# A change to a kernel

A Trainium2 kernel in raw Bass. Each change is traced through the code before it is run; then its result is given, and at the end why.

## The inputs

From the reference program:

~~~python
D_MODEL = 1024
BATCH = 1
SEQ = 512
DEPTH = 2
N_MEM = 256
EPS = 1e-6
SC_WIDTH = D_MODEL // 2
SC_GROUPS = 8
CONV_K = 3
POOL_WIDTH = D_MODEL // 2
POOL_WINDOWS = (2, 4, 8, 16)
POOL_GROUP = POOL_WIDTH // len(POOL_WINDOWS)
EVEN_IN = 3 * SC_WIDTH + POOL_WIDTH
EVEN_MIX = SC_WIDTH + POOL_WIDTH
ML_HEADS = 4
ML_HEAD_DIM = 128
ML_WIDTH = ML_HEADS * ML_HEAD_DIM
ML_CHUNK = 64
MLA_HEADS = 8
QK_NOPE = 64
QK_ROPE = 32
V_DIM = 64
Q_LORA = 384
KV_LORA = 256
MLA_WIDTH = MLA_HEADS * V_DIM
Q_BLOCK = 128
ROPE_THETA = 10000.0
ODD_SIZES = (ML_WIDTH, ML_WIDTH, ML_WIDTH, ML_WIDTH, 2 * ML_HEADS, Q_LORA, KV_LORA, QK_ROPE)
ODD_SPLIT = tuple(int(v) for v in np.cumsum(ODD_SIZES)[:-1])
ODD_IN = sum(ODD_SIZES)
ODD_MIX = ML_WIDTH + MLA_WIDTH
XA_HEADS = 4
XA_HEAD_DIM = 128
XA_WIDTH = XA_HEADS * XA_HEAD_DIM
FFN_HIDDEN = ((8 * D_MODEL + 3 * 256 - 1) // (3 * 256)) * 256
N_EVEN = (DEPTH + 1) // 2
N_ODD = DEPTH // 2
D_MIX = D_MODEL
N_DIRS = 2
DN_HEADS = 4
DN_DK = 128
def setup_inputs(seed=0):
    out = dict(first_inputs(seed))
    for name, value in second_inputs(seed + 1).items():
        if name != "x":
            out[name + "_2"] = value
    return out
def setup_inputs(seed=0):
    import zlib
    import numpy as np
    out = dict(_drawn_inputs(seed))
    spreads = {}
    factors = {'norm_xattn_g': 4.639,
     'mem_norm_g': 3.179,
     'od_q_norm_g': 8.0,
     'od_kv_norm_g': 6.548,
     'ffn1_norm_2': 3.444,
     'dn_norm_2': 19.439,
     'hy_f_freq_2': 8.0,
     'hy_norm_2': 13.217,
     'ffn2_norm_2': 5.882,
     'final_norm_2': 8.42}
    for name, (base, spread) in spreads.items():
        noise = np.random.default_rng([zlib.crc32(name.encode()), seed]).standard_normal(out[name].shape)
        drawn = base * np.exp(spread * noise) if base else spread * noise
        out[name] = __import__('jax').numpy.asarray(drawn.astype(out[name].dtype))
    for name, factor in factors.items():
        out[name] = (out[name] * factor).astype(out[name].dtype)
    return out
~~~

## The kernel

This version passes the check below. Parts that the changes do not touch are left out, as marked.

~~~python
from contextlib import ExitStack
import numpy as np
import concourse.bass as bass
from concourse import mybir
ALU = mybir.AluOpType
ACT = mybir.ActivationFunctionType
AX = mybir.AxisListType
F32 = mybir.dt.float32
F32R = mybir.dt.float32r
P = 128
S = 512
TC = S // P
D = 1024
KD = D // P
M_MEM = 256
# ... lines 16 to 18 left out
TILES = 16
EVEN_ORDER = [3, 2, 1, 0]
# ... lines 21 to 29 left out
    def __init__(self, kind, name="", gain="", src="", dest="", out="", chunks=0, n=0, c0=0, d0=0, k0=0,
                 nb=0, kc=0, upb=1, bpu=1, scale=1.0, layer=0, step=0, half=False, whole=False, first=0, hold=False):
        self.kind, self.name = kind, name
        self.gain = gain
        self.src, self.c0 = src, c0
        self.dest, self.d0 = dest, d0
# ... lines 36 to 39 left out
        self.nb, self.kc, self.upb, self.bpu = nb, kc, upb, bpu
        self.layer, self.step = layer, step
# ... lines 42 to 49 left out
def linear(name, nblocks, kc, upb=1, bpu=1, out="fm", **kw):
# ... lines 51 to 63 left out
def schedule():
    stages = []
# ... lines 66 to 100 left out
    for st in stages:
        st.reader = reader
        if st.kind == "norm" and st.src == "X":
            reader = st
        st.plain = plain
        st.late = st.kind == "norm" and st.src == "X"
        st.fused = st.gain == "ffn1n0"
        st.own, st.early, st.turned = st.n, 0, 0
        plain += st.kind == "latent"
        if st.kind in ("norm", "rms"):
# ... lines 111 to 117 left out
        st.opens = st.kind == "linear" and prev is not None and prev.late
# ... lines 119 to 122 left out
        elif st.kind not in ("silu_qk", "rope", "net", "prep"):
# ... lines 124 to 126 left out
        st.next_unit = u
        st.u0, st.b0, st.h0, st.nrm, st.ffn = u, b, h, norms, ffns
        st.sq0, st.su0, st.sa0 = squared, summed, added
        st.paired = st.kind in ("norm", "rms") and st.src in ("X", "HY")
        st.alone = st.late and st.own == st.n
        st.nth = seen.get(st.kind, 0)
# ... lines 133 to 156 left out
    for n, st in enumerate(hyenas):
        st.nrm_hy = n
        joined = stages[stages.index(st) + 1]
        joined.joins = st
        st.joined_by = joined
    for st in stages:
        st.n_blocks = b
        st.last = st.kind == "linear" and st.u0 + st.nu == u
# ... lines 165 to 169 left out
def units_plain(w, kc=None):
    kc = w.shape[0] // P
# ... lines 172 to 182 left out
def pack_weights(t, stages):
    even = [c * P for c in EVEN_ORDER]
    units = []
    for st in stages:
# ... lines 187 to 314 left out
def hyena_constants():
# ... lines 316 to 320 left out
    feats = np.concatenate([t, np.cos(ang), -np.sin(ang)], 1).astype(f32)
# ... lines 322 to 337 left out
def const_columns():
# ... lines 339 to 345 left out
    rot = np.zeros((P, P), np.float32)
# ... lines 347 to 359 left out
def build(nc, wall, xT, memT, params, consts, pos, poolw, params2, consts2, feats, decays, mats, filters, out):
    stages, n_units = schedule()
# ... lines 362 to 366 left out
    with ctx:
# ... lines 368 to 384 left out
        def sem(name):
            return ctx.enter_context(nc.semaphore(name))
# ... lines 387 to 392 left out
        RAW = [place(f"RAW{i}", [P, TILES * P]) for i in range(2)]
        WH = [place(f"WH{i}", [P, TILES * P], F32R) for i in range(2)]
        WL = [place(f"WL{i}", [P, TILES * P], F32R) for i in range(2)]
        mem_at = top[0]
        MEM = place("MEM", [P, KD, M_MEM])
        PAR = place("PAR", [P, n_par])
        CON = place("CON", [P, n_const])
        ONES = place("ONES", [P, P])
        EPSC = place("EPSC", [P, 1])
        T = place("T", [P, 2, S])
        SQ = place("SQ", [P, 2, S])
# ... lines 404 to 423 left out
        EV_S = put("EV_S", [P, 2, S])
        EV_PD = put("EV_PD", [P, 4, S])
        POOLW = put("POOLW", [P, 4, P])
        MSQ = put("MSQ", [P, KD, M_MEM])
        put = arena(low)
        XQ = put("XQ", [P, XH, S])
# ... lines 430 to 435 left out
        OZ = put("OZ", [P, 18, S])
        MV = put("MV", [P, TC, S])
        QM = put("QM", [96, 8, S])
        KM = put("KM", [96, 8, S])
        VM = put("VM", [P, TC, S])
        LSQ = place("LSQ", [P, 2, S], at=low + 4 * S * (18 + 4 + 8))
        MPT = OZ[:, 0:5, :].rearrange("p a b -> p (a b)")
        QR = put("QR", [P, 2, S])
        MP = place("MP", [P, TC, S], at=put.at[0] - 4 * 2 * S)
        MS = place("MS", [P, 3, TC], at=put.at[0] + 4 * 2 * S)
        COS = place("COS", [P, S], at=put.at[0])
        SIN = place("SIN", [P, S], at=put.at[0] + 4 * S)
# ... lines 448 to 459 left out
        POSI = place("POSI", [P, S], mybir.dt.int32, at=low)
        ANG = place("ANG", [P, 4, S], at=low + 4 * S)
        DEST = {"XQ": XQ, "OZ": OZ, "MV": MV, "QM": QM, "KM": KM, "VM": VM, "QR": QR}
# ... lines 463 to 465 left out
        rot = CON[:, ccol["rot"][0]:ccol["rot"][0] + P]
# ... lines 467 to 475 left out
        ACC = ctx.enter_context(nc.psum_tensor("ACC", [P, 4, S], F32))
        MIX = ctx.enter_context(nc.psum_tensor("MIX", [P, 4, S], F32))
# ... lines 478 to 483 left out
        fin_var = sem("fin_var")
# ... lines 485 to 491 stand in the diff
        unit_done = sem("unit_done")
        block_done = sem("block_done")
# ... lines 494 to 521 left out
        mem_dve = sem("mem_dve")
# ... lines 523 to 533 stand in the diff
        ma_exp = sem("ma_exp")
# ... lines 535 to 548 left out
        ml_ssq = sem("ml_ssq")
# ... lines 550 to 556 stand in the diff
        dn_sq = sem("dn_sq")
# ... lines 558 to 593 left out
        dn_upd = sem("dn_upd")
# ... lines 595 to 601 stand in the diff
        hy_arg = sem("hy_arg")
        hy_sin = sem("hy_sin")
# ... lines 604 to 611 stand in the diff
        kf_fd = sem("kf_fd")
# ... lines 613 to 627 left out
        def periods(eng, st, body):
            n = -(-st.nb // (2 * st.bpu))
            lo = 1 if st.opens else 0
# ... lines 631 to 637 stand in the diff
                for i in range(lo, hi):
                    body(i)
            for i in range(max(hi, lo), n):
# ... lines 641 to 648 left out
        def in_period(st, i):
            per = 2 * st.bpu
            return range(min(per, st.nb - i * per) if isinstance(i, int) else per)
        hyena_out = [st for st in stages if st.joins]
        latent = [st for st in stages if st.kind == "latent"][0]
        def unit_of(st, i, j):
# ... lines 655 to 660 stand in the diff
            return MIX[:, 2, :] if h < 3 else ACC[:, 3 if after_cells % 2 == 0 else 0, :]
        def bank_order(st, n):
            turned = n % 2 and hyena_out[st.layer].b0 % 2
            return (2, 3, 0, 1) if turned else (0, 1, 2, 3)
        def causal_scores(h):
            one, two = 2 * (h % 2), 2 * (h % 2) + 1
# ... lines 667 to 669 left out
        def done_after(st, i, j):
            n, add = unit_of(st, i, (j // st.bpu + 1) * st.upb)
            return n + add
        pcol2, n_par2 = param2_columns()
        ccol2, cvals2 = const2_columns()
        PAR2 = place("PAR2", [P, n_par2], at=mem_at)
        CON2 = place("CON2", [P, cvals2.shape[1]], at=mem_at + (4 * n_par2 + 31) // 32 * 32)
# ... lines 677 to 694 left out
        WMLP = put("WMLP", [64, 192])
# ... lines 696 to 726 left out
        WF = place("WF", [P, 2, 2, S], at=x_at)
        DEC = place("DEC", [P, 4, S], at=x_at + 4 * 4 * S)
# ... lines 729 to 738 left out
        FEAT = place("FEAT", [33, S], at=(nc.sbuf_usable_end - 4 * S) // 32 * 32)
# ... lines 740 to 745 left out
        def _(sp):
            sp.dma_start(PAR[:], params).then_inc(par_landed, 16)
            sp.dma_start(RAW[0][:, 0:8 * P], wall[0:1, :, 0:8 * P]).then_inc(half_landed, 16)
            sp.dma_start(X[:, 0:2, :], xT[:, 0:2, :]).then_inc(x_landed[0], 16)
            sp.dma_start(RAW[0][:, 8 * P:], wall[0:1, :, 8 * P:]).then_inc(w_landed[0], 16)
            sp.dma_start(X[:, 2:4, :], xT[:, 2:4, :]).then_inc(x_landed[1], 16)
            sp.dma_start(X[:, 4:8, :], xT[:, 4:8, :]).then_inc(x_landed[2], 16)
            def load(st, i, j):
                n, add = unit_of(st, i, j)
                if isinstance(i, int) and n + add == 0:
                    return
# ... lines 757 to 768 stand in the diff
                    L = st.layer
                    for h in range(4):
                        sp.wait_ge(dn_at, 4 * L + h + 1)
# ... lines 772 to 776 left out
                    sp.wait_ge(blocks_sent, 512 * (L + 1))
                    sp.dma_start(BG[0:64], blocks_in[0:64]).then_inc(blocks_landed, 16)
                    sp.dma_start(BA[64:128], blocks_in[64:128]).then_inc(blocks_landed, 16)
                    sp.wait_ge(blocks_solved, L + 1)
                    sp.dma_start(blocks_out, BX[:]).then_inc(solved_sent, 16)
                    sp.wait_ge(solved_sent, 16 * (L + 1))
                    sp.wait_ge(dn_zero, 3 * L + 3)
                    for p in range(2):
                        for b in range(4):
                            rows = slice(32 * b, 32 * b + 32)
                            for d, dst in ((0, XI), (1, XIT)):
                                src = blocks_out.rearrange("(d b p m) r x -> d b p r m x", d=2, b=4, p=2)[d, b, p]
                                sp.dma_start(dst[rows, d, 8 * p:8 * p + 8, rows], src).then_inc(solved_landed[p], 16)
                if st.kind == "hyena":
                    sp.wait_ge(kf_k, 2 * st.layer + 2)
                if st.kind == "linear":
                    periods(sp, st, lambda i: [load(st, i, j) for j in range(len(in_period(st, i)) * st.upb // st.bpu)])
            for k in range(KD // 2):
                sp.wait_ge(out_ready, k + 1)
                sp.dma_start(out[:, 2 * k:2 * k + 2, :], X[:, 2 * k:2 * k + 2, :]).then_inc(out_done, 16)
            sp.wait_ge(out_done, 16 * KD // 2)
        @block.gpsimd
        def _(pool):
# ... lines 800 to 815 stand in the diff
                    pool.dma_start(FWK[:].rearrange("p a b c d -> p (a b c d)"), mats[:, 0:2048]).then_inc(kf_fwd, 16)
# ... lines 817 to 845 left out
# ... lines 846 to 863 stand in the diff
                    pool.tensor_scalar(WF[64:P, :, 1, :], WF[64:P, :, 0, :], -1.0, None, ALU.mult).then_inc(kf_grown, 1)
        @block.tensor
        def _(pe):
# ... lines 867 to 870 left out
            def keep_clock(bank, n):
                for _ in range(n):
                    pe.matmul(bank[:, 0:P], ONES[:], ONES[:], start=True, stop=True)
            def pe_linear(st):
# ... lines 875 to 877 left out
                def period(i):
# ... lines 879 to 886 left out
                    for j in in_period(st, i):
                        b = i * bpp + (st.b0 + j)
                        pair = (st.b0 + j) % 2
                        first_block = st.opens and isinstance(i, int) and i == j == 0
# ... lines 891 to 896 stand in the diff
                            slot = n % 2
                            first_unit = isinstance(i, int) and n + add == 0
                            if first_unit:
                                pe.wait_ge(half_lo, 1)
                            else:
                                pe.wait_ge(w_lo, n + add + 1)
# ... lines 903 to 947 left out
                            if j % st.bpu == st.bpu - 1:
                                last.then_inc(unit_done, 1)
                        if st.name == "od_rest" and (i, j) == (1, 0):
# ... lines 951 to 956 stand in the diff
# ... lines 957 to 1039 left out
            def pe_norm(st):
# ... lines 1041 to 1047 stand in the diff
                    sum_paired(st)
# ... lines 1049 to 1073 left out
            def memory_scale():
# ... lines 1075 to 1081 stand in the diff
                        pooled_group(at, g)
            def pooled_group(at, g):
                pe.wait_ge(pooled, at + 1)
                pe.matmul(MIX[:, g, :], POOLW[:, g, :], EV_PD[:, at, :], start=True, stop=True).then_inc(pool_ready, 1)
            def pe_xattn(st):
                o = st.nth * XH
                def scores(h):
                    if h < 2:
                        pe.wait_ge(block_done, st.b0 - 1 + h)
                    if h >= 2:
                        pe.wait_ge(xs_exp, o + h - 1)
                    for tc in range(TC):
                        dst = ACC[:, 2 * (h % 2):2 * (h % 2) + 2, :].rearrange("p a (b n) -> p (a b) n", b=2)[:, tc]
# ... lines 1095 to 1428 left out
                signal_spectrum(1, 0, (0, 1)).then_inc(hy_sp, 1)
# ... lines 1430 to 1436 stand in the diff
                    rhs, rows = T[0:64, 1, :], 64
                pe.matmul(MIX[0:64, 1, :], WMLP[0:rows, 64 * st.step:64 * st.step + 64], rhs, start=True, stop=True)\
                    .then_inc(hy_lin, 1)
            def pe_hyena(st):
# ... lines 1441 to 1471 left out
                inverse(2 * L)
# ... lines 1473 to 1489 stand in the diff
                        n = P * (tc + 1)
# ... lines 1491 to 1601 left out
            for st in stages:
                {"linear": pe_linear, "norm": pe_norm, "rms": pe_norm, "mem": lambda st: None, "latent": lambda st: None,
                 "even": pe_even, "xattn": pe_xattn, "rope": lambda st: None, "mla": pe_mla, "mlstm": pe_mlstm,
                 "net": pe_net, "prep": pe_prep, "silu_qk": lambda st: None, "delta": pe_delta, "hyena": pe_hyena}[st.kind](st)
# ... lines 1606 to 1618 stand in the diff
                        b = i * (2 * st.bpu) + (st.b0 + j)
                        pair = (st.b0 + j) % 2
                        for q in range(st.upb):
# ... lines 1622 to 1641 stand in the diff
                                act.wait_ge(unit_done, st.u0)
                                late_hi(st.feeds, c, c + 2)
                            act.wait_ge(block_done, b + 1)
                            square_pair(st.feeds, c // 2)
                        if st.name == "od_rest" and (i, j) == (0, 0):
# ... lines 1647 to 1652 stand in the diff
                        if st.out in ("conv5", "conv3"):
                            act.wait_ge(block_done, b + 1)
                            for m in range(2):
                                ch = i * 4 + (2 * (st.first + j) + m)
                                dst = DEST[st.dest][:, bass.ds(ch, 1), :].rearrange("p a n -> p (a n)")
# ... lines 1658 to 1665 left out
                        if st.out == "even" and j == 0:
                            act.wait_ge(unit_done, done_after(st, i, j))
# ... lines 1668 to 1777 left out
            def copy_turned(st, h):
# ... lines 1779 to 1782 left out
                act.activation(XPT[:, h % 2, :, :], MIX[:, 0:2, :], ACT.Copy).then_inc(xs_copied, 1)
            def act_mem(st):
                hi_chunks(st.h0, range(KD), M_MEM)
            def latent_squares():
                act.wait_ge(block_done, [st.b0 for st in stages if st.name == "od_rest"][0])
# ... lines 1788 to 1790 left out
                act.activation(T[:, 1, :], OZ[:, 2, :], ACT.Square).then_inc(sq_ready, 1)
# ... lines 1792 to 1795 left out
            def act_latent(st):
                act.wait_ge(unit_done, st.next_unit)
                act.wait_ge(norm_done, st.plain + 1)
# ... lines 1799 to 1805 stand in the diff
            def memory_root():
# ... lines 1807 to 1813 left out
            def act_prep(st):
                L = st.layer
                if st.step == 1:
                    act.wait_ge(silu_done, 2 * L + 1)
                    for m in range(4):
                        dst = SQ[:] if m == 0 else SQ6[:, 2 * m - 2:2 * m, :]
                        act.activation(dst, DQ[:, 2 * m:2 * m + 2, :], ACT.Square).then_inc(dn_sq, 1)
# ... lines 1821 to 1843 left out
            def act_delta(st):
# ... lines 1845 to 1847 left out
                def decays(h):
# ... lines 1849 to 1960 left out
            def act_hyena(st):
                L = st.layer
                for o in range(2):
                    n = 2 * L + o
                    if o:
                        for half in (1, 0):
                            act.wait_ge(hy_zt, 4 * L + 4 - half)
                            act.activation(ZT[:, 2 * half:2 * half + 2, :], MIX[:, 2 * half:2 * half + 2, :], ACT.Copy).then_inc(hy_ztc, 1)
# ... lines 1969 to 1976 left out
                split_hi(st.next_unit + 1, 0, 0)
            def act_rope(st):
                if st.step == 0:
                    return
# ... lines 1981 to 1996 stand in the diff
                                           scale=96.0 ** -0.5, accum_out=MS[:, 1, tc:tc + 1])
                        if tc == 1:
                            a.then_inc(ma_freed, 1)
                    a.then_inc(ma_exp, 1)
                    if h:
                        copy_causal(h - 1, 2)
                    if h >= 3 and h % 2:
                        hi_chunks(st.h0 + h // 2 - 1, [4 + h // 2 - 1])
                for part in range(3):
                    copy_causal(7, part)
                hi_chunks(st.h0 + 3, [7])
# ... lines 2008 to 2052 left out
            act.activation(WH[0][:, 0:8 * P], RAW[0][:, 0:8 * P], ACT.Copy).then_inc(half_hi, 1)
            for st in stages:
                {"linear": act_linear, "norm": act_norm, "rms": act_rms, "mem": act_mem, "latent": act_latent,
                 "even": act_even, "xattn": act_xattn, "rope": act_rope, "mla": act_mla, "mlstm": act_mlstm,
                 "net": act_net, "prep": act_prep, "silu_qk": act_silu_qk, "delta": act_delta, "hyena": act_hyena}[st.kind](st)
        @block.vector
# ... lines 2059 to 2067 stand in the diff
                scale = RS_OD if st.name[:3] == "od_" else RS[:]
                scale2 = scale.unsqueeze(1).to_broadcast([P, 2, S])
# ... lines 2070 to 2076 stand in the diff
                    v.wait_ge(fin_gain, 1)
# ... lines 2078 to 2084 stand in the diff
                        pair = (st.b0 + j) % 2
                        for q in range(st.upb):
                            if st.bpu == 1 or j % st.bpu == 0:
                                n, add = unit_of(st, i, j * st.upb + q if st.bpu == 1 else j // st.bpu)
                                if st.out == "conv5" or st.opens and isinstance(i, int) and i == 0:
                                    continue
                                if st.half and isinstance(i, int) and i == j == 0:
# ... lines 2092 to 2099 stand in the diff
                        if st.opens and isinstance(i, int) and i == j == 0:
                            split_lo(st.u0 + 2, 0, i)
                            v.wait_ge(scale_ready, st.norm.nrm + 1)
                            step(v.tensor_copy(scale, MIX[:, 1, :]))
                        two = ACC[:, 2 * pair:2 * pair + 2, :]
                        off = i * (2 * st.bpu) + (j + (st.first if st.out == "fm" else 0))
                        if st.out in ("conv5", "conv3"):
                            taps = (0, 1, 3, 4) if st.out == "conv5" else (0, 2)
                            mid = 2 if st.out == "conv5" else 1
                            cv = i * 2 + (12 * st.layer + (6 if st.out == "conv3" else 0) + st.first + j + 1)
# ... lines 2110 to 2116 stand in the diff
                                    ch = i * 4 + (2 * (st.first + j) + m)
                                    sh = k - mid
                                    to = slice(max(0, -sh), S - max(0, sh))
                                    fr = slice(max(0, sh), S - max(0, -sh))
                                    w = PAR2[:, bass.ds(ch + (pcol[f"{st.out}{st.layer}"][0] + 12 * k), 1)]
                                    dst = DEST[st.dest][:, bass.ds(ch, 1), to].rearrange("p a n -> p (a n)")
# ... lines 2123 to 2128 left out
                        elif st.out == "fm" and st.half and isinstance(off, int) and off == st.nb - 1:
                            v.tensor_tensor(DEST[st.dest][:, 2 * off, :], two[:, 0, :], scale, ALU.mult).then_inc(block_done, 1)
                        elif st.out == "fm" and st.scaled:
                            v.tensor_tensor(DEST[st.dest][:, bass.ds(off * 2, 2), :], two, scale2, ALU.mult).then_inc(block_done, 1)
# ... lines 2133 to 2138 left out
                        elif st.out == "fm":
                            v.tensor_copy(DEST[st.dest][:, bass.ds(off * 2, 2), :], two).then_inc(block_done, 1)
                        elif st.out == "fm_mem":
                            v.tensor_copy(XK[:, bass.ds(off * 2, 2), :], two[:, :, 0:M_MEM]).then_inc(block_done, 1)
                        elif st.out == "tm_mem":
                            v.tensor_copy(XV[:, :, bass.ds(off * 256, 256)],
                                          ACC[:, 2 * pair, :].rearrange("p (b n) -> p b n", b=2)).then_inc(block_done, 1)
                        elif st.out == "tm" and st.scaled:
                            v.tensor_tensor(DEST[st.dest][:, :, bass.ds(off * 256, 256)],
                                            two.rearrange("p a (b n) -> p (a b) n", b=2),
                                            RN[:, 4, :].unsqueeze(2).to_broadcast([P, TC, 256]), ALU.mult).then_inc(block_done, 1)
# ... lines 2150 to 2159 stand in the diff
                            if st.feeds and 2 * off < st.feeds.early:
                                v.wait_ge(block_done, b + 1)
# ... lines 2162 to 2166 left out
                        elif st.out == "ffn":
                            f = i * 2 + (st.ffn * KF + j)
                            v.tensor_tensor(SG[:], two[:, 0, :], scale, ALU.mult).then_inc(gate_ready, 1)
                            if not (isinstance(i, int) and f < 2):
                                v.wait_ge(hid_ready, f - 1)
                            v.tensor_tensor(T[:, j, :], two[:, 1, :], scale, ALU.mult).then_inc(block_done, 1)
                            v.wait_ge(block_done, b + 1)
# ... lines 2174 to 2197 left out
                        elif st.out == "even":
# ... lines 2199 to 2201 left out
                            v.tensor_tensor(EV_XB[:, i:i + 1, :], two[:, 1:2, :], one, ALU.mult).then_inc(block_done, 1)
                            v.wait_ge(block_done, b + 1)
# ... lines 2204 to 2207 left out
                                v.tensor_tensor(MSQ[:, 0:4, :], MSQ[:, 0:4, :], MSQ[:, 4:8, :], ALU.add).then_inc(mem_dve, 1)
# ... lines 2209 to 2215 stand in the diff
                    if c < n and h0 + c >= 2:
# ... lines 2217 to 2219 left out
                    if c:
                        v.wait_ge(h_hi, h0 + c)
                        v.tensor_tensor(HL[:, dests[c - 1], 0:width], T[:, (h0 + c - 1) % 2, 0:width],
                                        HH[:, dests[c - 1], 0:width], ALU.subtract).then_inc(h_ready, 1)
# ... lines 2224 to 2316 left out
            def pooled_values(at):
# ... lines 2318 to 2320 left out
                for d in range(g + 1):
                    sh = 1 << d
                    dst = EV_S[:, d % 2, :]
# ... lines 2324 to 2360 left out
            def dve_even(st):
                v.wait_ge(block_done, st.b0)
                def lo(c):
# ... lines 2364 to 2381 left out
            def dve_xattn(st):
# ... lines 2383 to 2400 left out
                def lo(c):
                    v.wait_ge(h_hi, st.h0 + c + 1)
                    v.tensor_tensor(HL[:, c, :], T[:, (st.h0 + c) % 2, :], HH[:, c, :], ALU.subtract).then_inc(h_ready, 1)
# ... lines 2404 to 2414 left out
                lo(0)
                for c in range(1, XH):
                    chunk(c)
# ... lines 2418 to 2424 stand in the diff
                    step(v.tensor_scalar(ANG[:, 1, :], ANG[:, 0, :], TURN, quarter, ALU.mult, ALU.add))
                    step(v.tensor_scalar(ANG[:, 1, :], ANG[:, 1, :], ROUND, None, ALU.add))
                    step(v.tensor_scalar(ANG[:, 1, :], ANG[:, 1, :], ROUND, None, ALU.subtract))
                    step(v.scalar_tensor_tensor(ANG[:, dst, :], ANG[:, 1, :], -PI2[0], ANG[:, 0, :], ALU.mult, ALU.add))
                    step(v.scalar_tensor_tensor(ANG[:, dst, :], ANG[:, 1, :], -PI2[1], ANG[:, dst, :], ALU.mult, ALU.add))
                    step(v.scalar_tensor_tensor(ANG[:, dst, :], ANG[:, 1, :], -PI2[2], ANG[:, dst, :], ALU.mult, ALU.add))
# ... lines 2431 to 2451 stand in the diff
                        if tc == 1:
# ... lines 2453 to 2462 left out
                def pair(c):
# ... lines 2464 to 2481 left out
            def dve_mlstm(st):
# ... lines 2483 to 2504 left out
                def statistics(part, heads):
                    v.wait_ge(ml_ssq, heads[-1] + 1)
                    cols = lambda k: cell_columns(k, heads)
# ... lines 2508 to 2603 left out
            def dve_delta(st):
# ... lines 2605 to 2696 left out
                v.tensor_tensor(GT[:, 9, 0], BETA[:, 0], ELG[:, 0], ALU.mult)
# ... lines 2698 to 2704 stand in the diff
                    decayed_filters(1, q)
# ... lines 2706 to 2850 left out
def kernel(**inputs):
# ... lines 2852 to 2854 left out
    stages, _ = schedule()
# ... lines 2856 to 2869 left out
    args = [nc.dram_tensor(n, a.shape, mybir.dt.from_np(a.dtype), kind="ExternalInput").ap() for n, a in arrays.items()]
    args.append(nc.dram_tensor("y", (P, KD, S), F32, kind="ExternalOutput").ap())
# ... lines 2872 to 2875 left out
~~~

## The check

Each version is built for the chip and then run in the instruction-level simulator with its race detector on. The run must end, and the outputs must be finite and agree with the reference within bounds. A version can fail by a data race, a semaphore race, a deadlock, NaN or inf, wrong values, a read of memory that it has not written, or a refusal by the build. The simulator fills memory that was never written with NaN and refuses most reads of bytes that still belong to an earlier tile.

## Change 1, to the kernel above

~~~diff
--- before.py
+++ after.py
@@ -485,7 +485,10 @@
         fin_root = sem("fin_root")
         half_lo = sem("half_lo")
         x_landed = [sem(f"x_landed{i}") for i in range(3)]
-        mem_landed = sem("mem_landed")
+        side_landed = sem("side_landed")
+        MEM_IN, POS_IN, PAR2_IN = 32, 48, 80
+        net_in = lambda layer: PAR2_IN + 96 * layer + 32
+        filters_in = lambda layer: PAR2_IN + 96 * layer + 96
         w_landed = [sem(f"w_landed{i}") for i in range(2)]
         w_hi = sem("w_hi")
         w_lo = sem("w_lo")
@@ -523,11 +526,11 @@
         mem_pe = sem("mem_pe")
         out_ready = sem("out_ready")
         out_done = sem("out_done")
-        pos_landed = sem("pos_landed")
         angle_ready = sem("angle_ready")
         rope_act = sem("rope_act")
         rotated = sem("rotated")
         rope_done = sem("rope_done")
+        nope_copied = sem("nope_copied")
         ma_scores = sem("ma_scores")
         ma_max = sem("ma_max")
         ma_freed = sem("ma_freed")
@@ -550,7 +553,6 @@
         ml_var = sem("ml_var")
         ml_root = sem("ml_root")
         ml_diag = sem("ml_diag")
-        par2_landed = sem("par2_landed")
         cv_center = sem("cv_center")
         cv_done = sem("cv_done")
         silu_done = sem("silu_done")
@@ -595,7 +597,6 @@
         dn_s = sem("dn_s")
         dn_o = sem("dn_o")
         dn_oc = sem("dn_oc")
-        hy_w = sem("hy_w")
         hy_m = sem("hy_m")
         hy_mi = sem("hy_mi")
         hy_lin = sem("hy_lin")
@@ -604,8 +605,6 @@
         hy_zero = sem("hy_zero")
         x_out = sem("x_out")
         x_back = sem("x_back")
-        kf_dec = sem("kf_dec")
-        kf_w = sem("kf_w")
         kf_grown = sem("kf_grown")
         kf_fwd = sem("kf_fwd")
         kf_f = sem("kf_f")
@@ -631,7 +630,7 @@
             hi = n - 1 if st.last or st.nb % (2 * st.bpu) else n
             for i in range(lo):
                 body(i)
-            if hi - lo > 2 and st.out != "even" and st.name != "od_rest":
+            if hi - lo > 2 and not unrolled(st):
                 with eng.Fori(lo, hi) as i:
                     body(i)
             else:
@@ -655,6 +654,18 @@
             return st.u0 + j, i * (2 * st.upb)
         cell_h0 = [st.h0 for st in stages if st.kind == "mlstm"][0]
         after_cells = [st.b0 for st in stages if st.name == "od_out"][0]
+        unit_tiles = []
+        for st in stages:
+            if st.kind == "linear":
+                for j in range(st.nu):
+                    unit_tiles.append(2 * (st.kc - 8 * (st.upb - 1)) if st.upb > 1 and j % st.upb == st.upb - 1 else
+                                      2 * st.kc if st.bpu == 1 and st.kc < 8 else TILES)
+        def unit_columns(n, add, st):
+            if isinstance(add, int):
+                return P * unit_tiles[n + add]
+            return P * max(unit_tiles[n:min(st.u0 + st.nu + 2, n_units):2 * st.upb])
+        nope_blocks = [b for st in stages if st.out == "nope" for b in (st.b0, st.b0 + 1)]
+        unrolled = lambda st: st.out == "even" or st.name in ("od_rest", "kv_nope", "kv_v")
         def cell_columns(k, heads):
             return LN[:, k, :].rearrange("p (c h) -> p c h", c=TC)[:, :, heads[0]:heads[-1] + 1]
         def head_sums(h):
@@ -757,12 +768,8 @@
                 if not (isinstance(i, int) and n + add < 2):
                     sp.wait_ge(w_hi, n + add - 1)
                     sp.wait_ge(w_lo, n + add - 1)
-                tiles = TILES
-                if st.upb > 1 and j % st.upb == st.upb - 1:
-                    tiles = 2 * (st.kc - 8 * (st.upb - 1))
-                elif st.bpu == 1 and st.kc < 8:
-                    tiles = 2 * st.kc
-                sp.dma_start(RAW[n % 2][:, 0:tiles * P], wall[bass.ds(n + add, 1), :, 0:tiles * P])\
+                cols = unit_tiles[n] * P
+                sp.dma_start(RAW[n % 2][:, 0:cols], wall[bass.ds(n + add, 1), :, 0:cols])\
                     .then_inc(w_landed[n % 2], 16)
             for st in stages:
                 if st.kind == "delta":
@@ -800,16 +807,16 @@
             pool.wait_ge(x_landed[1], 16)
             pool.dma_start(CON[:], consts).then_inc(con_landed, 16)
             pool.wait_ge(w_landed[1], 16)
-            pool.dma_start(MEM[:], memT).then_inc(mem_landed, 16)
-            pool.dma_start(POOLW[:], poolw).then_inc(mem_landed, 16)
+            pool.dma_start(MEM[:], memT).then_inc(side_landed, 16)
+            pool.dma_start(POOLW[:], poolw).then_inc(side_landed, 16)
             for st in stages:
                 if st.kind == "rope" and st.step == 0:
                     pool.wait_ge(block_done, st.b0)
-                    pool.dma_start(POSI[:], pos).then_inc(pos_landed, 16)
+                    pool.dma_start(POSI[:], pos).then_inc(side_landed, 16)
                 if st.kind == "linear" and st.name == "ffn1_gu":
                     pool.wait_ge(block_done, st.b0)
-                    pool.dma_start(PAR2[:], params2).then_inc(par2_landed, 16)
-                    pool.dma_start(CON2[:], consts2).then_inc(par2_landed, 16)
+                    pool.dma_start(PAR2[:], params2).then_inc(side_landed, 16)
+                    pool.dma_start(CON2[:], consts2).then_inc(side_landed, 16)
                 if st.kind == "delta":
                     l = st.layer
                     pool.wait_ge(block_done, st.b0)
@@ -846,18 +853,18 @@
                 if st.kind == "net" and st.step == 0:
                     l = st.layer
                     pool.wait_ge(block_done, st.b0 - 8)
-                    pool.dma_start(WMLP[:], filters[l][:, 0:192]).then_inc(hy_w, 16)
-                    pool.dma_start(FEAT[:], feats).then_inc(hy_w, 16)
+                    pool.dma_start(WMLP[:], filters[l][:, 0:192]).then_inc(side_landed, 16)
+                    pool.dma_start(FEAT[:], feats).then_inc(side_landed, 16)
                     pool.dma_start(x_kept, X[:]).then_inc(x_out, 16)
                     pool.wait_ge(x_out, 16 * (l + 1))
                     pool.wait_ge(h_ready, st.reader.h0 + KD)
                     pool.wait_ge(sq_ready, st.reader.sq0 + KD // 2)
                     wout = filters[l][:, 192:].rearrange("p (b o n) -> p b o n", b=2, o=2)
-                    pool.dma_start(DEC[:], decays).then_inc(kf_dec, 16)
+                    pool.dma_start(DEC[:], decays).then_inc(side_landed, 16)
                     for k in range(2):
-                        pool.dma_start(WF[0:64, :, k, :], wout[:, 0]).then_inc(kf_w, 16)
-                    pool.dma_start(WF[64:P, :, 0, :], wout[:, 1]).then_inc(kf_w, 16)
-                    pool.wait_ge(kf_w, 48 * (l + 1))
+                        pool.dma_start(WF[0:64, :, k, :], wout[:, 0]).then_inc(side_landed, 16)
+                    pool.dma_start(WF[64:P, :, 0, :], wout[:, 1]).then_inc(side_landed, 16)
+                    pool.wait_ge(side_landed, filters_in(l))
                     pool.tensor_tensor(WF[64:P, :, 0, :], WF[64:P, :, 0, :], grow[64:P].unsqueeze(1).to_broadcast([64, 2, S]), ALU.mult)\
                         .then_inc(kf_grown, 1)
                     pool.wait_ge(kf_grown, 2 * l + 1)
@@ -891,6 +898,8 @@
                         second_block = st.opens and isinstance(i, int) and i == 0 and j == 1
                         if not (isinstance(i, int) and b < 2):
                             pe.wait_ge(block_done, b - 1)
+                        if isinstance(i, int) and b - 2 in nope_blocks:
+                            pe.wait_ge(nope_copied, nope_blocks.index(b - 2) + 1)
                         for q in range(st.upb):
                             ju = j * st.upb + q if st.bpu == 1 else j // st.bpu
                             n, add = unit_of(st, i, ju)
@@ -951,6 +960,13 @@
                             latent_sums()
                         if st.name == "od_rest" and (i, j) == (2, 0):
                             latent_scales()
+                        if (st.name, j) == ("uq_nope", 1):
+                            pe.matmul(MIX[0:32, 2, :], rot[0:32, 0:32], OZ[0:32, 5, :], start=True, stop=True).then_inc(rotated, 1)
+                        if (st.name, j) == ("kv_nope", 0):
+                            pe.wait_ge(block_done, st.b0)
+                            for m in range(2):
+                                mm = pe.matmul(MIX[:, m, :], rot, QR[:, m, :], start=True, stop=True)
+                            mm.then_inc(rotated, 1)
                         if st.out == "even" and (i, j) == (2, 0):
                             memory_sums()
                         if st.out == "even" and (i, j) == (3, 0):
@@ -1041,7 +1057,7 @@
                 if st.src == "HY":
                     return
                 if st.gain == "ffn1n0":
-                    pe.wait_ge(par2_landed, 32)
+                    pe.wait_ge(side_landed, PAR2_IN)
                 if st.paired and not st.late:
                     if st.gain == "final2":
                         keep_clock(MIX[:, 2, :], 15)
@@ -1075,7 +1091,7 @@
                 pe.wait_ge(mem_dve, 2)
                 pe.matmul(MIX[:, 1, 0:M_MEM], ONES[:], DIAG[:, 0:M_MEM], start=True, stop=True).then_inc(mem_pe, 1)
             def pe_even(st):
-                pe.wait_ge(mem_landed, 32)
+                pe.wait_ge(side_landed, MEM_IN)
                 pe.wait_ge(mem_dve, 3)
                 for at, g in enumerate(EVEN_ORDER):
                     if g:
@@ -1430,7 +1446,7 @@
             def pe_net(st):
                 n = 3 * st.layer + st.step
                 if st.step == 0:
-                    pe.wait_ge(hy_w, 32 * (st.layer + 1))
+                    pe.wait_ge(side_landed, net_in(st.layer))
                     rhs, rows = FEAT[:], 33
                 else:
                     pe.wait_ge(hy_sin, n)
@@ -1473,17 +1489,16 @@
                 next_spectrum(2 * L + 1)
                 inverse(2 * L + 1)
             def pe_mla(st):
-                pe.wait_ge(block_done, st.b0)
-                for m in range(2):
-                    pe.matmul(MIX[:, m, :], rot, QR[:, m, :], start=True, stop=True).then_inc(rotated, 1)
-                pe.matmul(MIX[0:32, 2, :], rot[0:32, 0:32], OZ[0:32, 5, :], start=True, stop=True).then_inc(rotated, 1)
-                keep_clock(ACC[:, 0, :], 13)
+                assert st.b0 % 2 == 0
+                pe.wait_ge(block_done, st.b0 - 1)
+                pe.wait_ge(nope_copied, 4)
                 def scores(h):
                     if h == 0:
-                        pe.wait_ge(rope_done, 2)
-                        pe.wait_ge(rope_act, 2)
+                        pe.wait_ge(rope_act, 3)
+                    if h == 1:
+                        pe.wait_ge(block_done, st.b0)
                     if h == 4:
-                        pe.wait_ge(rope_done, 3)
+                        pe.wait_ge(rope_act, 4)
                     if h >= 2:
                         pe.wait_ge(ma_exp, h - 1)
                     for tc in (3, 2, 0, 1):
@@ -1606,13 +1621,14 @@
         @block.scalar
         def _(act):
             step = Steps(act, act_step)
-            def split_hi(n, add, i):
+            def split_hi(n, add, i, st=None):
                 if n >= n_units and isinstance(add, int):
                     return
                 act.wait_ge(w_landed[n % 2], add * 8 + 16 * (n // 2 + 1))
                 if not (isinstance(i, int) and n + add < 2):
                     act.wait_ge(unit_done, n + add - 1)
-                act.activation(WH[n % 2][:], RAW[n % 2][:], ACT.Copy).then_inc(w_hi, 1)
+                cols = unit_columns(n, add, st)
+                act.activation(WH[n % 2][:, 0:cols], RAW[n % 2][:, 0:cols], ACT.Copy).then_inc(w_hi, 1)
             def act_linear(st):
                 def period(i):
                     for j in in_period(st, i):
@@ -1622,20 +1638,20 @@
                             if st.bpu == 1 or j % st.bpu == 0:
                                 n, add = unit_of(st, i, j * st.upb + q if st.bpu == 1 else j // st.bpu)
                                 if st.out == "conv5":
-                                    split_hi(n + 2, add, i)
+                                    split_hi(n + 2, add, i, st)
                                     continue
                                 if st.half and isinstance(i, int) and i == j == 0:
                                     continue
                                 if st.opens and isinstance(i, int) and i == 0:
                                     if j == 0:
-                                        split_hi(n + 2, add, i)
+                                        split_hi(n + 2, add, i, st)
                                     continue
                                 if (st.joins or st.name == "od_out") and i == 0:
                                     if j == 0:
-                                        split_hi(n + 2, add, i)
+                                        split_hi(n + 2, add, i, st)
                                     continue
                                 if not st.hold and not (st.last and isinstance(i, int) and n + add + 1 >= n_units):
-                                    split_hi(n + 1, add, i)
+                                    split_hi(n + 1, add, i, st)
                         if st.feeds and b < st.b0 + st.nb - 1:
                             c = 2 * (b - st.b0)
                             if c < st.feeds.early:
@@ -1647,6 +1663,14 @@
                             latent_squares()
                         if st.name == "od_rest" and (i, j) == (1, 1):
                             latent_roots()
+                        if (st.name, j) == ("kv_nope", 1):
+                            key_roped()
+                        if st.name == "kv_v":
+                            query_roped(j)
+                        if st.out == "nope":
+                            act.wait_ge(unit_done, done_after(st, i, j))
+                            dst = DEST[st.dest][0:64, 4 * j:4 * j + 4, :].rearrange("p (m e) n -> p m e n", e=2)
+                            act.activation(dst[:, :, 1, :], ACC[64:128, 2 * pair:2 * pair + 2, :], ACT.Copy).then_inc(nope_copied, 1)
                         if st.out == "ffn":
                             act.wait_ge(gate_ready, i * 2 + (st.ffn * KF + j + 1))
                             act.activation(SG[:], SG[:], ACT.Silu).then_inc(silu_ready, 1)
@@ -1799,7 +1823,7 @@
                 for c in range(5):
                     act.activation(HH[:, c, :], OZ[:, c, :], ACT.Copy).then_inc(h_hi, 1)
             def memory_squares():
-                act.wait_ge(mem_landed, 32)
+                act.wait_ge(side_landed, MEM_IN)
                 for half in range(2):
                     a = act.activation(MSQ[:, 4 * half:4 * half + 4, :], MEM[:, 4 * half:4 * half + 4, :], ACT.Square)
                 a.then_inc(mem_act, 1)
@@ -1981,16 +2005,20 @@
                 act.wait_ge(angle_ready, 2)
                 act.activation(SIN[:], ANG[:, 2, :], ACT.Sin)
                 act.activation(COS[:], ANG[:, 3, :], ACT.Sin).then_inc(rope_act, 1)
-            def act_mla(st):
+            def key_roped():
                 act.wait_ge(rope_done, 1)
                 act.activation(KM[64:96, :, :], SQ[0:32, 0, :].unsqueeze(1).to_broadcast([32, 8, S]), ACT.Copy).then_inc(rope_act, 1)
+            def query_roped(m):
+                act.wait_ge(rope_done, m + 2)
+                for j in range(4):
+                    a = act.activation(QM[64:96, 4 * m + j, :], QR[32 * j:32 * j + 32, m, :], ACT.Copy)
+                a.then_inc(rope_act, 1)
+            def act_mla(st):
                 for h in range(8):
                     if h:
                         copy_causal(h - 1, 0)
                         copy_causal(h - 1, 1)
                         act.wait_ge(ma_turned, 3 * h)
-                    else:
-                        act.wait_ge(rope_done, 3)
                     act.wait_ge(ma_max, h + 1)
                     for tc in (1, 3, 2, 0):
                         a = act.activation(MP[:, tc, 0:P * (tc + 1)], causal_scores(h)[tc], ACT.Exp, bias=MS[:, 0, tc:tc + 1],
@@ -2059,9 +2087,10 @@
         def _(v):
             step = Steps(v, dve_step)
             fin = Steps(v, fin_step)
-            def split_lo(n, add, i):
+            def split_lo(n, add, i, st=None):
                 v.wait_ge(w_hi, n + add + 1)
-                v.tensor_tensor(WL[n % 2][:], RAW[n % 2][:], WH[n % 2][:], ALU.subtract).then_inc(w_lo, 1)
+                cols = unit_columns(n, add, st)
+                v.tensor_tensor(WL[n % 2][:, 0:cols], RAW[n % 2][:, 0:cols], WH[n % 2][:, 0:cols], ALU.subtract).then_inc(w_lo, 1)
             def dve_linear(st):
                 per = {"ffn": 2, "even": 7, "conv5": 14, "conv3": 6}.get(st.out, 0)
                 n0 = step.n + st.opens
@@ -2070,7 +2099,7 @@
                 if st.name == "od_in":
                     v.wait_ge(rope_act, 1)
                 if st.feeds and st.feeds.fused:
-                    v.wait_ge(par2_landed, 32)
+                    v.wait_ge(side_landed, PAR2_IN)
                     final, second = PAR[:, pcol["final"][0]:pcol["final"][0] + KD], PAR2[:, pcol["ffn1n0"][0]:pcol["ffn1n0"][0] + KD]
                     v.tensor_tensor(FG[:, 1, :], final, final, ALU.mult)
                     v.tensor_tensor(FG[:, 0, :], final, second, ALU.mult).then_inc(fin_gain, 1)
@@ -2078,7 +2107,7 @@
                 if st.name[0] == "b" and st.name[2:] == "out":
                     v.wait_ge(x_back, 16 * (int(st.name[1]) + 1))
                 def period(i):
-                    if not (st.opens and isinstance(i, int) and i == 0) and st.out != "even" and st.name != "od_rest":
+                    if not (st.opens and isinstance(i, int) and i == 0) and not unrolled(st):
                         step.n = i * per + n0
                     for j in in_period(st, i):
                         b = i * (2 * st.bpu) + (st.b0 + j)
@@ -2092,8 +2121,14 @@
                                     continue
                                 if (st.joins or st.name == "od_out") and i == 0 and j == 0:
                                     continue
+                                if st.name == "kv_v" and j == 1:
+                                    continue
                                 if not st.hold and not (st.last and isinstance(i, int) and n + add + 1 >= n_units):
-                                    split_lo(n + 1, add, i)
+                                    split_lo(n + 1, add, i, st)
+                        if (st.name, j) == ("kv_nope", 0):
+                            key_rope()
+                        if (st.name, j) in (("kv_nope", 1), ("kv_v", 0)):
+                            query_rope(int(st.name == "kv_v"))
                         if st.feeds and b >= st.b0 + 2 and not (st.bpu == 2 and j == 3):
                             add_pair(st.feeds, b - st.b0 - 1)
                         v.wait_ge(unit_done, done_after(st, i, j))
@@ -2110,7 +2145,7 @@
                             v.tensor_tensor(CVT[:, j], two, scale2, ALU.mult).then_inc(block_done, 1)
                             if st.out == "conv5" and i * 2 + j:
                                 n, add = unit_of(st, i, j)
-                                split_lo(n + 2, add, i)
+                                split_lo(n + 2, add, i, st)
                             v.wait_ge(cv_center, cv)
                             for k in taps:
                                 for m in range(2):
@@ -2150,10 +2185,11 @@
                         elif st.out == "tm":
                             v.tensor_copy(DEST[st.dest][:, :, bass.ds(off * 256, 256)],
                                           two.rearrange("p a (b n) -> p (a b) n", b=2)).then_inc(block_done, 1)
+                            if st.name == "kv_v" and j == 1:
+                                split_lo(st.u0 + st.nu, 0, i)
                         elif st.out == "nope":
                             dst = DEST[st.dest][0:64, 4 * off:4 * off + 4, :].rearrange("p (m e) n -> p m e n", e=2)
-                            v.tensor_copy(dst[:, :, 0, :], two[0:64])
-                            v.tensor_copy(dst[:, :, 1, :], two[64:128]).then_inc(block_done, 1)
+                            v.tensor_copy(dst[:, :, 0, :], two[0:64]).then_inc(block_done, 1)
                         elif st.out == "resid":
                             x2 = X[:, bass.ds(off * 2, 2), :]
                             v.scalar_tensor_tensor(x2, two, st.scale, x2, ALU.mult, ALU.add).then_inc(block_done, 1)
@@ -2209,7 +2245,7 @@
                             if i == 2:
                                 memory_diagonal()
                 periods(v, st, period)
-                if st.out != "even" and st.name != "od_rest":
+                if not unrolled(st):
                     step.n = n0 + per * st.nb // (2 * st.bpu)
             def chunks(h0, n, produce, dests, width=S):
                 for c in range(n + 1):
@@ -2418,7 +2454,7 @@
                     lo(c)
             def dve_rope(st):
                 if st.step == 0:
-                    v.wait_ge(pos_landed, 16)
+                    v.wait_ge(side_landed, POS_IN)
                     step(v.tensor_copy(ANG[:, 0, :], POSI[:]))
                     step(v.tensor_scalar(ANG[:, 0, :], ANG[:, 0, :], freq, None, ALU.mult))
                 for dst, quarter in [((2, 0.0), (3, 0.25))[st.step]]:
@@ -2431,21 +2467,19 @@
                     step(v.tensor_scalar(ANG[:, dst, :], ANG[:, dst, :], quarter * 2 * np.pi, PI_IN, ALU.add, ALU.min))
                     step(v.tensor_scalar(ANG[:, dst, :], ANG[:, dst, :], -PI_IN, None, ALU.max))
                 v.tensor_copy(RN[:, 5, 0:1], EPSC[:]).then_inc(angle_ready, 1)
-            def dve_mla(st):
+            def key_rope():
                 v.wait_ge(rope_act, 1)
-                v.wait_ge(rotated, 3)
+                v.wait_ge(rotated, 1)
                 step(v.tensor_tensor(T[0:32, 0, :], OZ[0:32, 5, :], COS[0:32, :], ALU.mult))
                 step(v.tensor_tensor(T[0:32, 1, :], MIX[0:32, 2, :], SIN[0:32, :], ALU.mult))
                 v.tensor_tensor(SQ[0:32, 0, :], T[0:32, 0, :], T[0:32, 1, :], ALU.add).then_inc(rope_done, 1)
-                v.wait_ge(rope_done, 1)
-                for m in range(2):
-                    step(v.tensor_tensor(T[:, 0, :], QR[:, m, :], COS[:], ALU.mult))
-                    step(v.tensor_tensor(T[:, 1, :], MIX[:, m, :], SIN[:], ALU.mult))
-                    for j in range(4):
-                        r = slice(32 * j, 32 * j + 32)
-                        a = v.tensor_tensor(QM[64:96, 4 * m + j, :], T[r, 0, :], T[r, 1, :], ALU.add)
-                    a.then_inc(rope_done, 1)
-                    v.wait_ge(rope_done, m + 2)
+            def query_rope(m):
+                v.wait_ge(rotated, 2)
+                v.wait_ge(rope_done, m + 1)
+                step(v.tensor_tensor(T[:, 0, :], QR[:, m, :], COS[:], ALU.mult))
+                step(v.tensor_tensor(T[:, 1, :], MIX[:, m, :], SIN[:], ALU.mult))
+                v.tensor_tensor(QR[:, m, :], T[:, 0, :], T[:, 1, :], ALU.add).then_inc(rope_done, 1)
+            def dve_mla(st):
                 def maximum(h):
                     v.wait_ge(ma_scores, 2 * h + 1)
                     for tc in (3, 2, 0, 1):
@@ -2698,7 +2732,7 @@
                 v.tensor_tensor(GT[:, 9, 1], BETA[:, 1, ::-1], ELG[:, 1, ::-1], ALU.mult)
                 v.tensor_copy(GT[:, 10, 0], EL[:, 0])
                 step(v.tensor_copy(GT[:, 10, 1], EL[:, 1, ::-1]))
-                v.wait_ge(kf_dec, 16 * (L + 1))
+                v.wait_ge(side_landed, filters_in(L))
                 for q in range(4):
                     decayed_filters(0, q)
                 for q in range(4):
~~~

### Trace

1. The hunks, in order.
- Semaphores: `mem_landed`, `pos_landed`, `par2_landed`, `hy_w`, `kf_dec` and `kf_w` become `side_landed`, with constants 32, 48, 80, `net_in` and `filters_in`. `nope_copied` is new.
- `periods` uses `unrolled(st)`. `unit_tiles` and `unit_columns` size the loads and splits of RAW, WH and WL.
- Pool: all side DMAs (MEM, POOLW, POSI, PAR2, CON2, WMLP, FEAT, DEC, WF) increment `side_landed`.
- PE: waits on `nope_copied`; the rotations go into `uq_nope` (MIX bank 2) and `kv_nope` (MIX banks 0, 1); `pe_mla` gets new waits.
- ACT: narrower `split_hi`, `key_roped`, `query_roped`, and the upper half of the nope copy.
- DVE: narrower `split_lo`, `key_rope`, `query_rope`, a split moved in `kv_v`, and DEC waited through `filters_in(L)`.

2. Weight columns. A static unit uses `P * unit_tiles[n + add]`, the same rule as the old load: `2 * (kc - 8*(upb-1))` for the last part, `2 * kc` for short single-block units, else 16. Can a looped split be too narrow? It takes the maximum over `unit_tiles[n:...:2*upb]`, which covers the unit of each trip and the lookahead of up to two units. The load still uses the base unit's width, as its old formula did. The splits cover what is loaded, so this closes.

3. Nope copy. DVE reads `two[0:64]`, ACT reads `ACC[64:128, ...]`. Could they collide in a bank? The Trainium skill's PSUM page puts the conflict at bank × 32-partition quadrant; these are quadrants 0-1 and 2-3. The destinations differ in `e`, 0 against 1. Reuse of the pair by block b waits `block_done` b-1 and `nope_copied` for b-2. With two blocks in each of two nope stages the counts are 1, 2, 3, 4, and `pe_mla` waits 4. Closed.

4. Rope. `rotated` becomes 1 after `uq_nope` j=1 and 2 after the pair of QR matmuls, which first wait `block_done, st.b0`, all blocks before `kv_nope`. DVE at `kv_nope` j=0 waits rotated 1 and makes `rope_done` 1. At j=1 it waits rotated 2 and `rope_done` 1 and makes 2; at `kv_v` j=0 it makes 3. ACT waits `rope_done` 1 at `kv_nope` j=1, 2 at `kv_v` j=0, 3 at `kv_v` j=1, so `rope_act` goes 1, 2, 3, 4. No cycle: each DVE product precedes the ACT wait, and PE issues the rotations before the later blocks. The earlier readers of MIX banks 0-2 are in lines left out.

5. MLA start. Head 0 uses ACC banks 0, 1; with `st.b0` even the last block (pair 1) used banks 2, 3. `block_done, st.b0 - 1` frees banks 0, 1, and head 1 waits `st.b0`. Heads 0-3 need `rope_act` 3, head 4 needs 4. MP begins where QR begins and covers QR, COS and SIN. Is its first write after their last reads? ACT waits `rope_done` 3, after DVE's reads of COS and SIN, and its own QR copies complete into `rope_act` 4, ahead in the same strict FIFO. Head 0's exp also waits `ma_max`, which follows the scores. Order holds for COS, SIN and PE's read of QR; the ACT QR copies precede the exp in queue order.

6. `kv_v` split. At j=1 DVE skips the early split and performs `split_lo(st.u0 + st.nu, 0, i)` after its block. ACT has already issued the matching hi split, whose `unit_done` condition concerns an earlier unit. PE needs the result only after the MLA stage. One `w_lo` increment per unit remains.

7. The shared semaphore, early part. MEM and POOLW bring 32. POSI is issued after `block_done, st.b0` of the rope stage; those blocks follow the PE wait for 32 in the even stage, assuming that stage precedes, as `od_in` after even suggests. POSI brings 48, waited by DVE. PAR2 and CON2 come after `block_done` of later DVE blocks, and bring 80, waited by PE and DVE at `ffn1n0`. Each batch is waited for before the next can be issued. These close.

8. The shared semaphore, net layer 0. Arithmetic: `net_in(0)` = 80+32 = 112, `filters_in(0)` = 80+96 = 176, `net_in(1)` = 208, `filters_in(1)` = 272. Increments: WMLP 16, FEAT 16, DEC 16, three WF transfers 48, so 96 per layer. Totals agree. The two halves of the batch remain: what stands between FEAT and DEC on the Pool queue?
`pool.dma_start(FEAT[:], feats).then_inc(side_landed, 16)`
`pool.dma_start(x_kept, X[:]).then_inc(x_out, 16)`
`pool.wait_ge(x_out, 16 * (l + 1))`
`pool.wait_ge(h_ready, st.reader.h0 + KD)`
`pool.wait_ge(sq_ready, ...)`
`pool.dma_start(DEC[:], decays).then_inc(side_landed, 16)`
None waits on FEAT or WMLP.

9. Does the wait on `x_out` imply FEAT landed? The Trainium skill's DMA page says that completion is not ordered between DMAs of one queue, that nothing orders the 16 engines, and that only the full count, not an intermediate value, means that all data has landed. So this review does not take a later x_kept completion as proof about FEAT. Do `h_ready` or `sq_ready` imply that PE passed its wait? `reader` is a norm traced before the net, so its counts are reached before PE comes to `pe_net`. Pool starts at `block_done, st.b0 - 8`, eight blocks ahead of PE's net position. DEC and WF can all be issued while PE is still in the preceding linear.

10. The reader: `pe.wait_ge(side_landed, net_in(st.layer))`, 112, then the matmul with `WMLP` and `FEAT`. If `x_out` does not imply that FEAT landed, possible sums are 80 + WMLP 16 + DEC 16 = 112 with FEAT outstanding; also partial counts of FEAT plus WF. Then different increments could meet the wait. The same page warns of exactly this for two in-flight DMAs on one semaphore. Before the change `hy_w` had only WMLP and FEAT, and 32 needed both; DEC was on `kf_dec`. That separation has gone. Layer 1 would repeat it at 208, after `filters_in(0)` = 176 has cleanly closed layer 0.

11. The `filters_in` waits, on Pool and on DVE, need all six transfers, and nothing later is issued before Pool has passed 176. They are sound.

12. Weighing. The column, nope and rope changes close on printed lines, apart from unseen earlier MIX users. The 112 wait likely does not: if the order is missing, it is missing on every schedule, even if the values happen to come out right. It would also leave the FEAT and WMLP reads unordered with their DMA writes, but the ambiguous wait would be the cause and be met first. The forecast is a semaphore race at `pe_net` step 0, with the reservation that a simulator that keeps one Pool queue's completions in order would let it through.

Verdict before the run: it fails with a semaphore race (chance of passing: 30 in 100).

### Result

The version failed with a data race.

~~~text
RaceCondition: Single-core race (core 0)
WRITE(MP_96) without proper synchronization with prior op READ(QR_95) which is Activation instruction #218, but this WRITE is only synchronized with Activation instructions through #217.
Prior Instruction I-14506 : ACT Activation wait:S[rope_done]>=3 out=[dt.float32@QM_91_set+264192:[[4096, 32], [1, 512]]] in=[dt.float32@QR_95_set+512:[[1024, 32], [1, 512]], 0, 1, 0] func=ActivationFunctionType.Copy 
Current Instruction I-14511 : ACT Activation wait:S[ma_max]>=1 out=[dt.float32@MP_96_set+512:[[2048, 128], [1, 256]], dt.float32@MS_97_set+5:[[12, 128], [1, 1]]] in=[dt.float32@MIX_set+1024:[[2048, 128], [1, 256]], dt.float32@MS_97_set+1:[[12, 128], [1, 1]], 0.10206207261596575, 0] func=ActivationFunctionType.Exp  update:S[ma_freed]++1
~~~

## Trying a fix

ACT instruction 218 is the first copy of `query_roped(1)`: it reads `QR[0:32, 1, :]` into `QM[64:96, 4, :]` after `rope_done` 3. The later ACT instruction is head 0's exp for `tc == 1`; it writes `MP` at +512, the same bytes as `QR` row 1. It waits `ma_max` 1, whose chain reaches PE's `rope_act` 3, so only m=0's copies are covered. Change 1 made ACT a reader of `QR`, and step 5 let queue order stand for completion. A repair can wait for `rope_act` 4 on ACT before the first exp; at the head of `act_mla` PE's start stays at 3. Steps 8 to 10 suspected a second unordered place: DEC and WF increments mixing into PE's `net_in` count. The patch also has Pool pass `net_in(l)` before it issues DEC.

~~~diff
--- before.py
+++ after.py
@@ -861,4 +861,5 @@
                     pool.wait_ge(sq_ready, st.reader.sq0 + KD // 2)
                     wout = filters[l][:, 192:].rearrange("p (b o n) -> p b o n", b=2, o=2)
+                    pool.wait_ge(side_landed, net_in(l))
                     pool.dma_start(DEC[:], decays).then_inc(side_landed, 16)
                     for k in range(2):
@@ -2015,4 +2016,5 @@
                 a.then_inc(rope_act, 1)
             def act_mla(st):
+                act.wait_ge(rope_act, 4)
                 for h in range(8):
                     if h:
~~~

`rope_act` reaches 4 with the last of the four copies, issued before `act_mla`, so the wait ends and orders every `QR` read before the `MP` writes. Pool's wait for 112 or 208 counts only transfers already issued, so it ends too, and DEC then follows every increment that PE counts. Neither adds a cycle. The remaining risk is a fault after the MLA start, likely in left-out lines or in the narrower weight splits; the printed counts favour a pass. Chance of passing: 80 in 100.

The patched version passed the check.

The run confirms that the `QR` race is gone and that the check reports no other fault once both waits are in; the patched version was not run on a chip. The wait for `rope_act` 4 cures the missing order and keeps PE's start at 3. Pool's wait for `net_in(l)` is sound by the code.

## Why change 1 failed

The deciding rule, which the message shows at work: an earlier read by ACT needs a wait or an explicit drain before a later ACT instruction writes its bytes. Before the change DVE, not ACT, read `QR` for the rope product, and the wait for `rope_done` 3 covered it.

The Trainium skill's pages call ScalarE strict FIFO yet say that back-to-back ACTIVATEs overlap by about 93 ns. Harm on a chip is not settled.

The trace in hindsight. Step 5 went wrong. It found the overlap of `MP` with `QR` and then closed it with "the ACT QR copies precede the exp in queue order", taking issue order for completion. The printed code showed the gap: `rope_act` 4 is waited only by `pe.wait_ge(rope_act, 4)` under `if h == 4`, and the diff deletes the `else` with `rope_done` 3. Even that old wait would not cover ACT's new reads. Step 12 repeated the error when it said that the rope changes close on printed lines.

The verdict of a failure held, but not its kind. Steps 8 to 12 named a semaphore race at `net_in`. The failing run stopped at the MLA stage with another fault, and the patched version adds Pool's wait before DEC, so neither run settles that forecast. The ambiguous sum of step 10 is a gap only if Pool's wait for `x_out` does not order DEC after WMLP and FEAT. Step 9's placing of Pool ahead of PE rested on a position in the schedule that the printed lines do not prove.

To carry over. When the last reader of aliased bytes is also the engine that next overwrites them, look for a wait, direct or through a chain of other engines, or an explicit drain, that covers the completion of that read; in this checker ACT's own queue order does not count.
